# A change to a kernel

A Trainium2 kernel in Tile. Each change is traced through the code before it is run; then its result is given, and at the end why.

## The inputs

From the reference program:

~~~python
D_MODEL = 1024
BATCH = 1
SEQ = 128
DEPTH = 1
DEC_BATCH = 1
DEC_SEQ = 1024
PAST_LEN = 128
GRID_W = 64
POOL_GROUPS = 4
POOL_GROUP_WIDTH = 128
POOL_WIDTH = POOL_GROUPS * POOL_GROUP_WIDTH
POOL_WINDOWS = (2, 4, 8, 16)
LRU_WIDTH = D_MODEL
LRU_HEADS = 16
LRU_HEAD_DIM = LRU_WIDTH // LRU_HEADS
CONV_WIDTH = 4
CONV_LEFT = 2
LRU_C = 8.0
N_EXPERTS = 16
EXPERT_FF = 2048
CAPACITY_FACTOR = 2
N_MOD = 6
IN_WIDTH = POOL_WIDTH + LRU_WIDTH + 2 * D_MODEL
EPS = 1e-6
kernel_name = 'hybrid_pool_rglru_ecmoe_diffusion_step'
_drawn_inputs = setup_inputs
def setup_inputs(seed: int = 0) -> dict:
    key = jax.random.key(seed)
    ks = jax.random.split(key, 32)
    f32 = jnp.float32
    D, P, R, H, Dh, E, F = D_MODEL, POOL_WIDTH, LRU_WIDTH, LRU_HEADS, LRU_HEAD_DIM, N_EXPERTS, EXPERT_FF
    def nrm(k, shape, s):
        return jax.random.normal(k, shape, f32) * s
    a0 = jax.random.uniform(ks[19], (DEPTH, 2, R), f32, 0.9, 0.999)
    return {
        'x_prompt': nrm(ks[0], (BATCH, SEQ, D), 1.0),
        'x_sample': nrm(ks[1], (DEC_BATCH, DEC_SEQ, D), 1.0),
        'state_lru': nrm(ks[2], (DEC_BATCH, DEPTH, 2, R), 0.5),
        'c': nrm(ks[3], (DEC_BATCH, D), 1.0),
        'c_ctx': nrm(ks[4], (D,), 1.0),
        'norm1_g': 1.0 + nrm(ks[5], (DEPTH, D), 0.02),
        'norm2_g': 1.0 + nrm(ks[6], (DEPTH, D), 0.02),
        'final_g': 1.0 + nrm(ks[7], (D,), 0.02),
        'w_mod': nrm(ks[8], (DEPTH, D, N_MOD * D), 0.5 * D ** -0.5),
        'b_mod': nrm(ks[9], (DEPTH, N_MOD * D), 0.02),
        'w_in': nrm(ks[10], (DEPTH, D, IN_WIDTH), D ** -0.5),
        'pool_w': nrm(ks[11], (DEPTH, POOL_GROUPS, POOL_GROUP_WIDTH, POOL_GROUP_WIDTH), POOL_GROUP_WIDTH ** -0.5),
        'pool_scale': 1.0 + nrm(ks[12], (DEPTH, P), 0.02),
        'conv_w': nrm(ks[13], (DEPTH, CONV_WIDTH, R), CONV_WIDTH ** -0.5),
        'conv_b': nrm(ks[14], (DEPTH, R), 0.02),
        'lru_wr': nrm(ks[15], (DEPTH, 2, H, Dh, Dh), Dh ** -0.5),
        'lru_br': nrm(ks[16], (DEPTH, 2, R), 0.02),
        'lru_wi': nrm(ks[17], (DEPTH, 2, H, Dh, Dh), Dh ** -0.5),
        'lru_bi': nrm(ks[18], (DEPTH, 2, R), 0.02),
        'lru_lambda': jnp.log(a0) - jnp.log1p(-a0),
        'w_br_pool': nrm(ks[20], (DEPTH, P, D), P ** -0.5),
        'w_br_lru': nrm(ks[21], (DEPTH, R, D), R ** -0.5),
        'w_out': nrm(ks[22], (DEPTH, D, D), D ** -0.5),
        'router_w': nrm(ks[23], (DEPTH, D, E), D ** -0.5),
        'exp_w1': nrm(ks[24], (DEPTH, E, D, F), D ** -0.5),
        'exp_w3': nrm(ks[25], (DEPTH, E, D, F), D ** -0.5),
        'exp_w2': nrm(ks[26], (DEPTH, E, F, D), F ** -0.5),
    }
def setup_inputs(seed=0):
    import zlib
    import numpy as np
    out = dict(_drawn_inputs(seed))
    spreads = {}
    factors = {'state_lru': 6.698,
     'norm1_g': 3.91,
     'norm2_g': 8.0,
     'final_g': 7.812,
     'pool_scale': 8.0,
     'lru_br': 8.0,
     'lru_bi': 7.358,
     'conv_b': 3.486}
    for name, (base, spread) in spreads.items():
        noise = np.random.default_rng([zlib.crc32(name.encode()), seed]).standard_normal(out[name].shape)
        drawn = base * np.exp(spread * noise) if base else spread * noise
        out[name] = jnp.asarray(drawn.astype(out[name].dtype))
    for name, factor in factors.items():
        out[name] = (out[name] * factor).astype(out[name].dtype)
    return out
~~~

## The kernel

This version passes the check below. Parts that the changes do not touch are left out, as marked.

~~~python
from contextlib import ExitStack
import concourse.bass as bass
import concourse.tile as tile
from concourse import mybir
from concourse._compat import with_exitstack
from concourse.masks import make_identity
F32 = mybir.dt.float32
F32R = mybir.dt.float32r
BF16 = mybir.dt.bfloat16
I32 = mybir.dt.int32
U32 = mybir.dt.uint32
AF = mybir.ActivationFunctionType
OP = mybir.AluOpType
AX = mybir.AxisListType
PSUM = bass.MemoryType.PSUM
DRAM = bass.MemoryType.DRAM
P = 128
D = 1024
# ... lines 19 to 24 stand in the diff
NCH = T // CH
PW = 512
KP = PW // P
E = 16
FF = 2048
KF = FF // P
CAP = 128
PCAP = 16
S = CAP + PCAP
# ... lines 34 to 37 left out
GW = 64
WINDOWS = (2, 4, 8, 16)
@with_exitstack
def hybrid_step_kernel(ctx: ExitStack, tc: tile.TileContext, x_prompt, x_sample, state_lru, c, c_ctx,
# ... lines 42 to 45 left out
    V, A, G, PE, SY = nc.vector, nc.scalar, nc.gpsimd, nc.tensor, nc.sync
    def x_rows(i):
        return x_prompt[0] if i == 0 else x_sample[0, (i - 1) * P:i * P, :]
    const = ctx.enter_context(tc.tile_pool(name="const", bufs=1))
    dram = ctx.enter_context(tc.tile_pool(name="dram", bufs=1, space=DRAM))
    tpp = ctx.enter_context(tc.tile_pool(name="tpp", bufs=2, space=PSUM))
    ctx.enter_context(tc.manual_schedule())
    def tp_tile():
        return tpp.tile([P, 512], F32, name="tp")
# ... lines 55 to 58 left out
    rows_d = dram.tile([8, D], F32, name="rows_d")
    hn_d = dram.tile([SL, D], F32, name="hn_d")
    hp_d = dram.tile([SP, D], F32, name="hp_d")
    x3_d = dram.tile([SL, D], F32, name="x3_d")
# ... lines 63 to 65 left out
    big = p1.enter_context(tc.tile_pool(name="big", bufs=1))
    pst = ExitStack()
# ... lines 68 to 83 stand in the diff
    for nm, ap, n in (("state", state_lru, 16), ("bm", b_mod, 48), ("ps", pool_scale, 4)):
        IB[nm] = ofs
        G.dma_start(par_b[ofs:ofs + n], flat(ap, n))
        ofs += n
    n_b = ofs
    col_a = const.tile([P, P], F32, name="col_a")
    col_b = const.tile([P, P], F32, name="col_b")
# ... lines 91 to 101 left out
    def softplus():
        A.activation(l_a, lamc, AF.Abs)
        A.activation(l_e, l_a, AF.Exp, scale=-1.0)
        V.tensor_scalar(l_z, l_e, 2.0, None, op0=OP.add)
        V.reciprocal(l_z, l_z)
        V.tensor_tensor(l_z, l_e, l_z, op=OP.mult)
        V.tensor_tensor(l_q, l_z, l_z, op=OP.mult)
        V.tensor_scalar(l_a, l_q, 1.0 / 17.0, 1.0 / 15.0, op0=OP.mult, op1=OP.add)
        for n in (13, 11, 9, 7, 5, 3, 1):
            V.tensor_tensor(l_a, l_a, l_q, op=OP.mult)
            V.tensor_scalar(l_a, l_a, 1.0 / n, None, op0=OP.add)
        V.tensor_tensor(l_a, l_a, l_z, op=OP.mult)
        V.tensor_scalar(l_e, lamc, -1.0, 0.0, op0=OP.mult, op1=OP.max)
        V.scalar_tensor_tensor(l_a, l_a, 2.0, l_e, op0=OP.mult, op1=OP.add)
        V.tensor_scalar(pk, l_a, 8.0, None, op0=OP.mult)
        V.tensor_scalar(nk, l_a, -8.0, None, op0=OP.mult)
# ... lines 118 to 121 left out
        def go(s, which=(0, 1)):
# ... lines 123 to 133 left out
    modc = const.tile([P, 3, 2, 16], F32, name="modc")
    s1 = const.tile([P, 2, KD], F32, name="s1")
    modcol = const.tile([P, 8, KD], F32, name="modcol")
    st_c = const.tile([P, 2, KD], F32, name="st_c")
    ss1 = const.tile([P, NT], F32, name="ss1")
    ss2 = const.tile([P, NT], F32, name="ss2")
    ss3 = const.tile([P, NT], F32, name="ss3")
    rs1, go1 = rms(ss1, "a", NT)
# ... lines 142 to 150 stand in the diff
        h, l = hi, lo
        if len(sh) == 2:
            h = hi[:, :sh[0] * sh[1]].rearrange("p (a b) -> p a b", a=sh[0])
            l = lo[:, :sh[0] * sh[1]].rearrange("p (a b) -> p a b", a=sh[0])
        A.copy(h, raw)
        eng.tensor_tensor(l, raw, h.bitcast(F32), op=OP.subtract)
        return h, l
# ... lines 158 to 162 left out
        PE.matmul(out, whi, xhi, start=first, stop=False)
        PE.matmul(out, whi, xlo, start=False, stop=False)
        PE.matmul(out, wlo, xhi, start=False, stop=last)
    hn_hi = big.tile([P, KD, T], F32R, name="hn_hi", tag="H1")
    hn_lo = big.tile([P, KD, T], F32R, name="hn_lo", tag="H2")
    wm = w_mod[0]
    pmod = ExitStack()
    mrp = pmod.enter_context(tc.tile_pool(name="mrp", bufs=1, side="right"))
# ... lines 171 to 174 left out
        tv = t[:, :4 * na].rearrange("p (a r) -> p a r", r=4)
        bm = col_b[:, IB["bm"] + g * 16 + a0:IB["bm"] + g * 16 + a0 + na]
        mtmp = mrp.tile([P, na, 2], F32, name="mtmp", bufs=2)
        V.tensor_tensor(mtmp, tv[:, :, 0:2], bm[:, :, None].to_broadcast([P, na, 2]), op=OP.add)
        V.tensor_tensor(modc[:, g, :, a0:a0 + na].rearrange("p z a -> p a z"), tv[:, :, 2:4], mtmp, op=OP.add)
    seq = []
# ... lines 181 to 184 left out
    for j in range(2, 6):
        seq += [("g1", j), ("bp", j)]
    seq += [("g1", 6), ("g1", 7), ("bp", 6), ("bp", 7)]
# ... lines 188 to 196 stand in the diff
    need = []
    for i, (kind, j) in enumerate(seq):
        if kind == "m":
# ... lines 200 to 208 stand in the diff
            need.append((i, w[:, c0:c0 + P], KP if kind == "bp" else KD, P))
    raws, spl = {}, {}
    issued = [0]
    def issue(n):
# ... lines 213 to 219 stand in the diff
    def do_split(n):
# ... lines 221 to 231 stand in the diff
        hi, lo = w
        cs = slice(ch * CH, (ch + 1) * CH)
# ... lines 234 to 237 left out
    def dense(w, kt, xh, xl):
        a3 = acc_tile()
        for ch in range(NCH):
            dense_chunk(a3, w, kt, xh, xl, ch)
        return a3
    p0 = ExitStack()
    xsp = p0.enter_context(tc.tile_pool(name="xsp", bufs=1))
# ... lines 245 to 287 stand in the diff
                kk = 4 * h + k
# ... lines 289 to 383 stand in the diff
    p0.close()
    pst.close()
    psg = ExitStack()
    sgp = psg.enter_context(tc.tile_pool(name="sgp", bufs=2))
# ... lines 388 to 394 stand in the diff
    graw = lp.tile([P, 4, P], F32, name="graw")
    G.memset(graw, 0.0)
# ... lines 397 to 408 left out
        V.tensor_scalar(vc, vpad[:, 2:2 + LT], ca("cw", 16 + j), ca("cb", j), op0=OP.mult, op1=OP.add)
        for k, o in ((0, 0), (1, 1), (3, 3)):
            V.scalar_tensor_tensor(vc, vpad[:, o:o + LT], ca("cw", 8 * k + j), vc, op0=OP.mult, op1=OP.add)
# ... lines 412 to 414 left out
        G.tensor_tensor(vlo, vc, vhi.bitcast(F32), op=OP.subtract)
# ... lines 416 to 418 left out
        V.tensor_tensor(glo, graw, ghi.bitcast(F32), op=OP.subtract)
# ... lines 420 to 476 left out
    PADL = 16 * 80
    PADT = PADL + 144
    pool_sb = {}
    def pool_setup():
        dp = pdp.enter_context(tc.tile_pool(name="dp", bufs=1, reuse_waits="tile"))
# ... lines 482 to 484 left out
        pp = pool_sb["pool"] = ppk.enter_context(tc.tile_pool(name="pp", bufs=1, reuse_waits="tile"))
# ... lines 486 to 492 left out
        pool_sb["icp"] = icp = pp.tile([P, 4, P], F32, name="icp")
# ... lines 494 to 503 left out
        pool_sb["pwh"] = pp.tile([P, 4, P], F32R, name="pwh")
        pool_sb["pwl"] = pp.tile([P, 4, P], F32R, name="pwl")
    def pool_evac(g, a3):
        pp, ppad = pool_sb["pool"], pool_sb["pad"]
        lat = ppad[:, :PADL].rearrange("p (r c) -> p r c", c=80)[:, :, 8:8 + GW]
        pro = ppad[:, PADL + 8:PADL + 8 + SP]
        A.copy(pro, a3[:, 0, :SP])
# ... lines 511 to 516 stand in the diff
            nx = bufs[n % 2]
            l, r = (1, 0) if n == 0 else (1 << (n - 1), 1 << (n - 1))
            V.tensor_tensor(nx[:, a + l:b - r], cur[:, a:b - r - l], cur[:, a + l + r:b], op=OP.add)
            cur, a, b = nx, a + l, b - r
        pl = bufs[(g + 1) % 2][:, :T]
        cl = cur[:, :PADL].rearrange("p (r c) -> p r c", c=80)[:, :, 8:8 + GW]
        cp = cur[:, PADL + 8:PADL + 8 + SP]
        pll = pl[:, SP:].rearrange("p (r c) -> p r c", c=GW)
# ... lines 525 to 532 stand in the diff
            V.tensor_tensor(pwl, pwr, pwh.bitcast(F32), op=OP.subtract)
        ph = pp.tile([P, T], F32R, name="ph", tag="ph")
        plo = pp.tile([P, T], F32R, name="plo")
        V.tensor_copy(ph, pl)
        V.tensor_tensor(plo, pl, ph.bitcast(F32), op=OP.subtract)
        pool_sb[g] = (pl, ph, plo)
    def pool_mm(g):
        pl, ph, plo = pool_sb[g]
        a3 = acc_tile()
        for ch in range(NCH):
            cs = slice(ch * CH, (ch + 1) * CH)
            mm3(a3[:, ch, :CH], pool_sb["pwh"][:, g, :], pool_sb["pwl"][:, g, :], ph[:, cs], plo[:, cs], True, True)
        A.activation(pl.rearrange("p (a b) -> p a b", a=3), a3[:, :, :CH], AF.Copy, scale=cb("ps", g))
        V.tensor_copy(pool_sb["yh"][:, g, :], pl)
        G.tensor_tensor(pool_sb["yl"][:, g, :], pl, pool_sb["yh"][:, g, :].bitcast(F32), op=OP.subtract)
    mod_ps = {}
    def mod_block(q, h, w):
        t = mod_ps.setdefault(q, tp_tile() if h == 0 else None)
        hi, lo = w
        for k in range(4):
            kk = 4 * h + k
            PE.matmul(t[:, :256], cond[:, kk, :], hi[:, k, :], start=kk == 0, stop=False)
            PE.matmul(t[:, :256], cond[:, kk, :], lo[:, k, :], start=False, stop=kk == KD - 1)
        if h:
            mrow = mrp.tile([4, 256], F32, name="mrow", bufs=2)
# ... lines 558 to 576 stand in the diff
        sto = mrp.tile([64, P], F32, name="mr", bufs=1)[:16]
        A.copy(sto, t[:16, :P])
        SY.dma_start(new_state.rearrange("a b z (j q) -> (a b z j) q", q=P), sto)
# ... lines 580 to 584 left out
    late = []
# ... lines 586 to 591 left out
        a3 = dense(spl.pop(("g2", j)), KD, hn_hi, hn_lo)
# ... lines 593 to 602 left out
    for i in range(HEAD + 2, len(seq)):
# ... lines 604 to 610 left out
        if kind == "bl" and j == 0:
            mg_hi = pool_sb["dp"].tile([P, KD, T], F32R, name="mg_hi", tag="D")
# ... lines 613 to 619 stand in the diff
        if kind == "bp":
            a3 = dense(w, KP, pool_sb["yh"], pool_sb["yl"])
        elif kind == "bl":
            a3 = acc_tile()
            hi, lo = w
            parts = [(y_hi, (hi, lo)), (y_lo, (hi,))]
            for n, (y, ws) in enumerate(parts[::-1] if j == KD - 1 else parts):
                for ch in range(NCH):
                    cs = slice(ch * CH, (ch + 1) * CH)
# ... lines 629 to 632 left out
        else:
            a3 = dense(w, KD, hn_hi, hn_lo)
        for f in late:
            f()
        late = []
        if kind == "v":
            v_evac(a3)
            gates(j - 1)
            conv(j)
            do_split(i + 5)
# ... lines 643 to 649 stand in the diff
                scans(KD - 2)
                gates(KD - 1)
                do_split(i + 5)
                gates_rest(KD - 1)
            if j == 3:
                ppk.close()
                yhp = pyh.enter_context(tc.tile_pool(name="yhp", bufs=1, reuse_waits="tile"))
# ... lines 657 to 694 left out
    def row(r):
        return bass.AP(tensor=rows_d.tensor, offset=rows_d.offset + r * D, ap=[[0, P], [1, D]])
    pyh.close()
    wop = pyh.enter_context(tc.tile_pool(name="wop", bufs=1, reuse_waits="tile"))
# ... lines 699 to 733 left out
    acc2 = pw.enter_context(tc.tile_pool(name="acc2", bufs=6, space=PSUM, reuse_waits="tile"))
    g1r, mrows = [wo_g[:, KD * D:(KD + 1) * D].bitcast(F32), wop.tile([P, D], F32, name="g1r1")], {}
    for z in range(2):
        G.dma_start(g1r[z], row(z))
    x2s = {}
    for i in (1, 2):
        x2s[i] = sgp.tile([P, T], F32, name="sg")[:, :D]
# ... lines 741 to 745 left out
    route = ctx.enter_context(tc.tile_pool(name="route", bufs=1, side="right"))
    x2p = route.tile([P, D], F32, name="x2p")
    lg = route.tile([P, NT, E], F32, name="lg")
# ... lines 749 to 752 left out
    lgi = route.tile([P, E], I32, name="lgi")
# ... lines 754 to 766 left out
    rk = prk.enter_context(tc.tile_pool(name="rk", bufs=1, side="right", reuse_waits="tile"))
    ptk = ExitStack()
    tk = ptk.enter_context(tc.tile_pool(name="tk", bufs=2, side="right", reuse_waits="tile"))
# ... lines 770 to 789 left out
        mrows[z] = [tk.tile([P, D], F32, name=f"s2r{z}", bufs=1),
                    tk.tile([P, D], F32, name="t2r", bufs=1) if z else rk.tile([P, D], F32, name="t2r0", tag="arow")]
# ... lines 792 to 797 left out
        x2s[8] = tk.tile([P, D], F32, name="x2l", tag="s2r0", bufs=1)
# ... lines 799 to 802 left out
        hs = slice(h * 512, (h + 1) * 512)
# ... lines 804 to 809 left out
        ks = range(KD)
# ... lines 811 to 828 left out
        PE.matmul(out, xhi, whi, start=first, stop=False)
        PE.matmul(out, xlo, whi, start=False, stop=False)
        PE.matmul(out, xhi, wlo, start=False, stop=last)
    hns, hts, lts = {}, {}, {}
    def norm2_a(i):
        hns[i] = tk.tile([P, D], F32, name="hn", bufs=2)
        A.activation(hns[i], x2s[i], AF.Square, accum_out=ss2[:, i:i + 1])
# ... lines 836 to 870 left out
        V.tensor_reduce(m, l, axis=AX.X, op=OP.max)
# ... lines 872 to 875 left out
        V.tensor_reduce(m, l, axis=AX.X, op=OP.add)
# ... lines 877 to 880 left out
    wins = rk.tile([P, 8, 7], F32, name="wins")
    rank = rk.tile([P, 8], F32, name="rank")
    upto = route.tile([P, P], BF16, name="upto")
    ones = route.tile([P, P], BF16, name="ones")
# ... lines 885 to 887 left out
    def constants():
        G.iota(iof, pattern=[[1, P]], base=1, channel_multiplier=0, allow_small_or_imprecise_dtypes=True)
        G.iota(iop, pattern=[[0, 1]], base=1, channel_multiplier=1, allow_small_or_imprecise_dtypes=True)
# ... lines 891 to 897 stand in the diff
            for j in range(8):
                G.memset(bits[:, n, j:j + 1], j << (27 - 3 * n))
        G.memset(th, 0.0)
        G.memset(met, 1.0)
        V.tensor_scalar(tri, iof, iop, None, op0=OP.is_lt)
        V.tensor_scalar(upto, iof, iop, None, op0=OP.is_ge)
# ... lines 904 to 909 left out
    arow = None
    def first_row(a, b):
        nonlocal arow
        if a == 0:
            arow = rk.tile([P, SL], F32, name="arow")
        t = tp_tile()
        for i in range(a, b):
# ... lines 917 to 937 stand in the diff
        G.tensor_copy(p[:, :, :, 0], l)
        G.tensor_tensor(r, l, p[:, :, :, 0], op=OP.subtract)
# ... lines 940 to 955 left out
    def list_make(pool, e, hot):
        t = tp_tile()
        for i in range(8):
# ... lines 959 to 967 stand in the diff
        V.tensor_tensor(lgv[:, e:e + 1], c[:, 0:1], c[:, 6:7], op=OP.add)
    pval = route.tile([E, PCAP], F32, name="pval")
    pidx = route.tile([E, PCAP], U32, name="pidx")
# ... lines 971 to 973 left out
    pa_ = rk.tile([E, P], F32, name="pa")
# ... lines 975 to 1000 left out
        V.tensor_scalar(pgf, pgf, 1.0, None, op0=OP.add)
    def part_ranks(i0, i1, a, b, c):
        for i in range(i0, i1):
            first_rank(i, a, b, c)
# ... lines 1005 to 1042 left out
    ew = pe.enter_context(tc.tile_pool(name="ew", bufs=1, reuse_waits="tile"))
    chunks = []
    for e in range(E):
        for fb in range(4):
# ... lines 1047 to 1052 left out
    NC = len(chunks)
    RB, HB, AH, GQ, GH = 5, 6, 4, 1, 1
    M0 = 3
# ... lines 1056 to 1065 stand in the diff
            hl[n] = (ew.tile([P, 8, 256], F32R, name="hi", bufs=HB), ew.tile([P, 8, 256], BF16, name="lo", bufs=HB))
            A.copy(hl[n][0], raw[n])
    def split_lo(n, m=6):
        if 0 <= n < NC:
            hi, lo = hl[n]
            r = raw.pop(n)
# ... lines 1072 to 1080 stand in the diff
            split_hi(nxt[0])
            nxt[0] += 1
            while nxt[1] < nxt[0] - lag:
                split_lo(nxt[1], m)
                nxt[1] += 1
    def x_fetch(src, idx, tag="xg"):
        xg = ew.tile([P, D], F32, name="xg", tag=tag, bufs=2 if tag == "rows" else 1)
        G.indirect_dma_start(out=xg, out_offset=None, in_=src,
                             in_offset=bass.IndirectOffsetOnAxis(ap=idx, axis=0))
        return xg
# ... lines 1091 to 1125 stand in the diff
    def search():
        for n in range(10):
            V.tensor_tensor(cand, bits[:, n, :, None].to_broadcast([P, 8, E]),
# ... lines 1129 to 1141 left out
        V.tensor_tensor(gt, l8, tb, op=OP.is_gt)
        V.tensor_tensor(eq, l8, tb, op=OP.is_equal)
# ... lines 1144 to 1155 left out
        V.scalar_tensor_tensor(stb, stb, float(CAP), stb, op0=OP.is_le, op1=OP.mult)
        V.tensor_tensor(slo, sta, stb, op=OP.add)
        yield
    g2r = ep.tile([P, D], F32, name="g2r")
# ... lines 1160 to 1165 left out
    xps = {}
    def prompt_cols(g, pg):
        xps[g] = ep.tile([P, KD, P], F32, name="xp", tag="xp")
# ... lines 1169 to 1175 left out
    def x_parts(xf, eng=G):
        x2 = ep.tile([P, KD, 2 * S], F32R, name="x2")
        xb = ep.tile([P, KD, S], BF16, name="xb")
# ... lines 1179 to 1182 left out
    def first_x(xg):
        x2 = ep.tile([P, KD, 2 * S], F32R, name="x2")
        xb = ep.tile([P, KD, S], BF16, name="xb")
# ... lines 1186 to 1200 stand in the diff
    def products(ws, x2, xb, first, last, step=None):
        for a, w, k0 in ws:
# ... lines 1203 to 1218 left out
        return acc3.tile([P, 2, 512], F32, name="ac")
# ... lines 1220 to 1227 left out
        G.indirect_dma_start(out=x3_d[:, :], out_offset=bass.IndirectOffsetOnAxis(ap=lgi[:, e:e + 1], axis=0),
                             in_=rows, in_offset=None, compute_op=OP.add)
    sq4 = ep.tile([P, 8, 3], F32, name="sq4")
    last = {}
# ... lines 1232 to 1239 left out
        cs = slice(d0 * P, d1 * P)
# ... lines 1241 to 1253 left out
        cs = slice(d0 * P, d1 * P)
# ... lines 1255 to 1269 left out
        G.indirect_dma_start(out=x3_d.rearrange("r (h d) -> (r h) d", h=2),
                             out_offset=bass.IndirectOffsetOnAxis(ap=lgi2, axis=0),
                             in_=rows, in_offset=None, compute_op=OP.add)
# ... lines 1273 to 1287 left out
    def finish_prompt(g):
# ... lines 1289 to 1302 left out
        for h in range(2):
            hs = slice(h * 512, (h + 1) * 512)
            t = tp_tile()
            PE.matmul(t, oh, pr[:, hs], start=True, stop=True)
# ... lines 1307 to 1314 stand in the diff
    for e in range(E):
        x2, xb = X.pop(e)
# ... lines 1317 to 1319 left out
        for fb in range(4):
            hs = []
            for w in range(2):
                h = ep.tile([P, 4, S], F32, name=f"h{w}")
                for q in range(0, 2, GQ):
# ... lines 1325 to 1328 left out
                    for i in range(GQ):
                        sums(aa[i], h[:, 2 * (q + i):2 * (q + i) + 2])
                        base += 1
                        if (e, fb, w, q + i) == (0, 3, 1, 0):
                            for _ in find:
                                pass
                            hot = list_hot(ep, V, 1, slo[:, :, 1])
                        if (fb, w, q + i) != (3, 1, 1):
                            ahead(base + AH, M0 if e == 0 else 6)
# ... lines 1338 to 1343 stand in the diff
                if prev is not None and fb == 0 and w == 0:
                    finish(*prev)
                    prev = None
# ... lines 1347 to 1353 stand in the diff
                if e == 7 and (fb, w) == (3, 1):
                    prompt_cols(1, pgr)
# ... lines 1356 to 1367 left out
        ot = ep.tile([P, KD, S], F32, name="ot")
        if e % 8 == 0:
            yps[e // 8] = ep.tile([P, KD, P], F32, name="yps")
# ... lines 1371 to 1415 left out
        o = ew.tile([P, 8, 256], F32R, name="hi", bufs=HB).rearrange("p a b -> p (a b)")[:, :D].bitcast(F32)
# ... lines 1417 to 1447 left out
    junk = ew.tile([P, 8, 256], F32R, name="hi", bufs=HB).rearrange("p a b -> p (a b)")[:, :D].bitcast(F32)
    A.activation(junk, x2p, AF.Square, accum_out=ss3[:, 0:1])
# ... lines 1450 to 1457 left out
def kernel(**inputs):
# ... lines 1459 to 1465 left out
    for name in _INS:
        a = _np.ascontiguousarray(inputs[name])
        arrays[f"in_{name}_dram"] = a
        args.append(nc.dram_tensor(f"in_{name}_dram", a.shape, _mybir.dt.from_np(a.dtype), kind="ExternalInput").ap())
    for i, (shape, dtype) in enumerate(_OUTS):
        dt = _mybir.dt.from_np(_np.dtype(dtype))
        args.append(nc.dram_tensor(f"out_{i}_dram", shape, dt, kind="ExternalOutput").ap())
# ... lines 1473 to 1476 left out
~~~

## The check

Each version is built for the chip and then run in the instruction-level simulator with its race detector on. The run must end, and the outputs must be finite and agree with the reference within bounds. A version can fail by a data race, a semaphore race, a deadlock, NaN or inf, wrong values, a read of memory that it has not written, or a refusal by the build. The simulator fills memory that was never written with NaN and refuses most reads of bytes that still belong to an earlier tile. Tile gives a tile its slot at its first write; tiles of one tag take their slots in the order in which the code first writes them, while other ready work may be reordered; a deadlock over slots is found when the kernel is built.

## Change 1, to the kernel above

~~~diff
--- before.py
+++ after.py
@@ -19,6 +19,12 @@
 KD = D // P
 SP = 128
 SL = 1024
+NGT = 2
+G0, G1, GX, G2 = 3, 8, 9, 15
+FL, FM = 0, 0
+AG = (0, 6, 8, 10, 12, 14)
+DP = (1, 3, 5, 7)
+GM = range(12, 22)
 T = SP + SL
 NT = T // P
 CH = 384
@@ -68,16 +74,17 @@
     ini = pst.enter_context(tc.tile_pool(name="ini", bufs=1))
     ident = const.tile([P, P], F32, name="ident")
     make_identity(nc, ident)
+    zer = ini.tile([P, P], F32, name="zer")
+    V.memset(zer, 0.0)
     par_a = ini.tile([P, P], F32, name="par_a")
     par_b = ini.tile([P, P], F32, name="par_b")
     def flat(ap, n):
         return bass.AP(tensor=ap.tensor, offset=ap.offset, ap=[[P, n], [1, P]])
     IA, ofs = {}, 0
-    for nm, ap, n in (("c", c, 8), ("ctx", c_ctx, 8), ("n1", norm1_g, 8), ("n2", norm2_g, 8),
-                                     ("cw", conv_w, 32), ("cb", conv_b, 8), ("br", lru_br, 16),
-                                     ("bi", lru_bi, 16), ("lam", lru_lambda, 16)):
+    for nm, ap, n in (("n1", norm1_g, 8), ("n2", norm2_g, 8), ("cw", conv_w, 32), ("cb", conv_b, 8),
+                      ("br", lru_br, 16), ("bi", lru_bi, 16), ("lam", lru_lambda, 16)):
         IA[nm] = ofs
-        (A if nm in ("c", "ctx", "n1", "n2") else G).dma_start(par_a[ofs:ofs + n], flat(ap, n))
+        (A if nm in ("n1", "n2", "cb") else G).dma_start(par_a[ofs:ofs + n], flat(ap, n))
         ofs += n
     n_a = ofs
     IB, ofs = {}, 0
@@ -142,9 +149,11 @@
     rs2, go2 = rms(ss2, "b", NT)
     rs3, go3 = rms(ss3, "c", NT)
     pa = ExitStack()
-    acc = pa.enter_context(tc.tile_pool(name="acc", bufs=2, space=PSUM))
+    acc = pa.enter_context(tc.tile_pool(name="acc", bufs=1, space=PSUM))
+    turn = [0]
     def acc_tile():
-        return acc.tile([P, 3, 512], F32, name="a3")
+        turn[0] += 1
+        return acc.tile([P, 3, 512], F32, name="a3", tag=f"a3{(turn[0] + 1) % 2}")
     def split(raw, to=None, eng=V):
         hi, lo = to if to else [wp.tile([P, 1024], F32R, name=n) for n in ("hi", "lo")]
         sh = list(raw.shape[1:])
@@ -188,9 +197,9 @@
     full = [("v", 0), ("v", 1), ("g2", 0), ("g2", 1)]
     for n, jb in enumerate(seq[4:]):
         full.append(jb)
-        if n < 32:
+        if n < 32 - 2 * NGT:
             full.append(("m", n))
-    head = [("a", n) for n in range(8)] + [("v", 0), ("v", 1)] + [("a", n) for n in range(8, 16)]
+    head = [("a", n) for n in range(4)] + [("v", 0), ("v", 1)] + [("a", n) for n in range(4, 16)]
     seq = head + full[2:] + [("bl", j) for j in range(8)]
     HEAD, AR = len(head), 6
     first = {"v": 512, "p": 0, "g1": 1536, "g2": 2560, "bp": 0, "bl": 0}
@@ -200,9 +209,9 @@
             q, h = divmod(j, 2)
             need.append((i, wm[h * 512:(h + 1) * 512, 2048 + q * 256:2048 + (q + 1) * 256], 4, 256))
         elif kind == "a":
-            g, k = divmod(j, 8)
-            need.append((i, wm[k * P:(k + 1) * P, :2 * D].rearrange("p (z f) -> p z f", z=2)
-                         [:, :, g * 512:(g + 1) * 512], 2, 512))
+            g, h = divmod(j, 4)
+            need.append((i, wm[2 * h * P:2 * (h + 1) * P, :2 * D].rearrange("(k p) (z f) -> p k z f", p=P, z=2)
+                         [:, :, :, g * 256:(g + 1) * 256], 2, 512))
         else:
             w = w_br_pool[0] if kind == "bp" else w_br_lru[0] if kind == "bl" else w_in[0]
             c0 = first[kind] + j * P
@@ -213,7 +222,11 @@
         while issued[0] < min(n, len(need)):
             i, w, kt, nc_ = need[issued[0]]
             v = raw_tile(i)[:, :kt * nc_].rearrange("p (k f) -> p k f", k=kt)
-            SY.dma_start(v, w if seq[i][0] == "a" else w.rearrange("(k p) f -> p k f", p=P))
+            if seq[i][0] == "a":
+                for k in range(2):
+                    SY.dma_start(v[:, k].rearrange("p (z f) -> p z f", z=2), w[:, k])
+            else:
+                SY.dma_start(v, w.rearrange("(k p) f -> p k f", p=P))
             raws[i] = v
             issued[0] += 1
     done_split = [0]
@@ -221,11 +234,11 @@
         while done_split[0] < min(n, len(seq)):
             i = done_split[0]
             issue(i + 1)
-            if i < 8 and i % 2:
+            if seq[i][0] == "a" and seq[i][1] in DP:
                 spl[seq[i]] = raws.pop(i)
             else:
-                spl[seq[i]] = split(raws.pop(i), vsp[seq[i][1]] if seq[i] in head[8:10] else None,
-                                    G if seq[i][0] == "a" and i % 2 else V)
+                spl[seq[i]] = split(raws.pop(i), vsp[seq[i][1]] if seq[i] in head[4:6] else None,
+                                    G if (seq[i][0] == "a" and seq[i][1] in AG) or seq[i] == ("v", 1) or (seq[i][0] == "m" and seq[i][1] in GM) else V)
             done_split[0] += 1
             issue(i + (AR if i + AR < HEAD else 3))
     def dense_chunk(a3, w, kt, xh, xl, ch, hook=None):
@@ -245,43 +258,34 @@
     xs = xsp.tile([P, NT + 3, D], F32, name="xs")
     junk = xsp.tile([P, D], F32, name="junk")
     vsp = [[xsp.tile([P, 1024], F32R, name=f"v{n}{j}") for n in ("h", "l")] for j in range(2)]
+    SY.dma_start(junk[:KD, :P], flat(c_ctx, KD))
+    SY.dma_start(junk[KD:2 * KD, :P], flat(c, KD))
     for i in range(NT):
         SY.dma_start(xs[:, i + 3, :], x_rows(i))
     issue(AR)
-    def sq1(g):
-        for i in range(3 * g, 3 * g + 3):
+    def sq1(a, b):
+        for i in range(a, b):
             A.activation(junk, xs[:, i + 3, :], AF.Square, accum_out=ss1[:, i:i + 1])
     def norm1(g):
         for i in range(3 * g, 3 * g + 3):
             V.tensor_scalar(xs[:, i + 3, :], xs[:, i + 3, :], rs1[:, i:i + 1], None, op0=OP.mult)
-    zer = ini.tile([P, P], F32, name="zer")
-    G.memset(zer, 0.0)
     cond = mrp.tile([P, KD, P], F32R, name="cond")
     for k in range(KD):
         V.tensor_copy(cond[:, k, :], zer)
-    sq1(0)
-    sq1(1)
-    go1(slice(0, 6))
-    norm1(0)
-    norm1(1)
-    tpa = tp_tile()
-    PE.transpose(tpa[:, :n_a], par_a[:n_a], ident[:n_a, :n_a])
-    A.copy(col_a[:, :n_a], tpa[:, :n_a])
-    tpb = tp_tile()
-    PE.transpose(tpb[:, :n_b], par_b[:n_b], ident[:n_b, :n_b])
-    V.tensor_copy(col_b[:, :n_b], tpb[:, :n_b])
     sil = mrp.tile([P, 2, KD], F32, name="sil")
-    A.activation(sil[:, 0, :], col_a[:, IA["ctx"]:IA["ctx"] + KD], AF.Silu)
-    A.activation(sil[:, 1, :], col_a[:, IA["c"]:IA["c"] + KD], AF.Silu)
-    sil4 = mrp.tile([P, KD, 4], F32, name="sil4")
-    G.memset(sil4, 0.0)
+    sil4 = const.tile([P, KD, 4], F32, name="sil4")
+    V.memset(sil4, 0.0)
+    tpc = tp_tile()
+    PE.transpose(tpc[:, :2 * KD], junk[:2 * KD, :P], ident[:2 * KD, :2 * KD])
+    A.activation(sil, tpc[:, :2 * KD].rearrange("p (z k) -> p z k", z=2), AF.Silu)
+    A.activation(sil4[:, 0, :1], zer[:, :1], AF.Sqrt)
     for z in range(2):
         V.tensor_copy(cond[:, :, z], sil[:, z, :])
         V.tensor_copy(sil4[:, :, z], sil[:, z, :])
     for z in range(2):
         V.tensor_tensor(cond[:, :, 2 + z], sil[:, z, :], cond[:, :, z].bitcast(F32), op=OP.subtract)
     xv = xs[:, :NT].rearrange("p i d -> p (i d)").rearrange("p (g k t) -> p k g t", g=3, k=KD)
-    def x_cols1(g, h):
+    def x_cols1(g, h, eng):
         t = acc_tile()
         for i in range(3):
             for k in range(4):
@@ -289,95 +293,154 @@
                 PE.transpose(t[:, i, k * P:(k + 1) * P], xs[:, 3 * g + 3 + i, kk * P:(kk + 1) * P], ident)
         o = xv[:, 4 * h:4 * h + 4, g].rearrange("p k (i t) -> p i k t", i=3)
         v = t.rearrange("p i (k t) -> p i k t", k=4)
-        if h:
+        if eng is A:
             A.copy(o, v)
         else:
             V.tensor_copy(o, v)
+    def params():
+        tpa = tp_tile()
+        PE.transpose(tpa[:, :n_a], par_a[:n_a], ident[:n_a, :n_a])
+        V.tensor_copy(col_a[:, :n_a], tpa[:, :n_a])
+        tpb = tp_tile()
+        PE.transpose(tpb[:, :n_b], par_b[:n_b], ident[:n_b, :n_b])
+        V.tensor_copy(col_b[:, :n_b], tpb[:, :n_b])
     def hn_cols(k):
         for x, z in ((xv[:, k, 0, :SP], 0), (xv[:, k, 0, SP:], 1), (xv[:, k, 1:], 1)):
             V.tensor_scalar(x, x, s1[:, z, k:k + 1], modc[:, 0, z, k:k + 1], op0=OP.mult, op1=OP.add)
         A.copy(hn_hi[:, k, :].rearrange("p (g t) -> p g t", g=3), xv[:, k])
+    def hn_first(k):
+        for g in range(3):
+            for x, z in (((xv[:, k, 0, :SP], 0), (xv[:, k, 0, SP:], 1)), ((xv[:, k, 1:], 1),), ())[g]:
+                V.tensor_scalar(x, x, s1[:, z, k:k + 1], modc[:, 0, z, k:k + 1], op0=OP.mult, op1=OP.add)
+            A.copy(hn_hi[:, k, g * CH:(g + 1) * CH], xv[:, k, g])
+        for g in range(3):
+            cs = slice(g * CH, (g + 1) * CH)
+            V.tensor_tensor(hn_lo[:, k, cs], xv[:, k, g], hn_hi[:, k, cs].bitcast(F32), op=OP.subtract)
     def hn_low(k):
-        (G if k % 4 == 3 else V).tensor_tensor(
+        (G if k == 3 else V).tensor_tensor(
             hn_lo[:, k, :].rearrange("p (g t) -> p g t", g=3), xv[:, k],
             hn_hi[:, k, :].bitcast(F32).rearrange("p (g t) -> p g t", g=3), op=OP.subtract)
     mps = {}
-    def mod_first(g, k):
-        if k == 0:
-            mps[g] = [tp_tile(), tp_tile()]
-        w = spl.pop(("a", 8 * g + k))
-        if g == 0 and k % 2:
-            for z in range(2):
-                PE.matmul(mps[g][z][:4], sil4[:, k, :], w[:, z, :], start=False, stop=k == KD - 1)
-            return
-        hi, lo = w
-        for w in (hi, lo):
-            for z in range(2):
-                PE.matmul(mps[g][z][:4], cond[:, k, :4], w[:, z, :], start=w is hi and k == 0, stop=w is lo and k == KD - 1)
-    def mod_second(g):
-        mrow = xsp.tile([P, D], F32, name="mrow1", tag="junk")[:4].rearrange("p (z f) -> p z f", z=2)
-        A.copy(mrow[:, 0, :], mps[g][0][:4])
-        V.tensor_copy(mrow[:, 1, :], mps[g][1][:4])
+    sum4 = mrp.tile([4, 2], F32, name="sum4")
+    V.tensor_tensor(sum4, ident[:4, :2], ident[:4, 2:4], op=OP.add)
+    def mod_first(n):
+        q, h = divmod(n, 4)
+        t = mps.setdefault(q, None)
+        if t is None:
+            t = mps[q] = tp_tile()
+        w = spl.pop(("a", n))
+        fresh = n % 4 == (1 if q == 0 else 0)
+        last = n % 4 == (0 if n == 99 else 3)
+        for i in range(2):
+            k = 2 * h + i
+            if n in DP:
+                PE.matmul(t[:4], sil4[:, k, :], w[:, i, :], start=fresh and i == 0, stop=last and i == 1)
+            else:
+                for a in range(2):
+                    PE.matmul(t[:4], cond[:, k, :4], w[a][:, i, :], start=fresh and i == a == 0, stop=last and i == a == 1)
+    mrow1 = {}
+    def mod_low(q):
+        mrow1[q] = xsp.tile([P, D], F32, name="mrow1", tag="junk")[:4, :512]
+        A.copy(mrow1[q][:, :256], mps[q][:4, :256])
+        (A.copy if q else V.tensor_copy)(mrow1[q][:, 256:], mps[q][:4, 256:])
+    def mod_second(q):
         t = tp_tile()
-        for a in range(8):
-            PE.transpose(t[:, 4 * a:4 * a + 4], mrow[:, a // 4, (a % 4) * P:(a % 4 + 1) * P], ident[:4, :4])
-        tv = t[:, :32].rearrange("p (b a r) -> p b a r", b=2, r=4)
-        for b in range(2):
-            bm = col_b[:, IB["bm"] + 8 * b + 4 * g:IB["bm"] + 8 * b + 4 * g + 4]
-            mtmp = mrp.tile([P, 4, 2], F32, name="mtmp1", bufs=2)
-            V.tensor_tensor(mtmp, tv[:, b, :, 0:2], bm[:, :, None].to_broadcast([P, 4, 2]), op=OP.add)
-            V.tensor_tensor(modc[:, 0, :, 8 * b + 4 * g:8 * b + 4 * g + 4].rearrange("p z a -> p a z"),
-                            tv[:, b, :, 2:4], mtmp, op=OP.add)
-        for z in range(2):
-            V.scalar_tensor_tensor(s1[:, z, 4 * g:4 * g + 4], modc[:, 0, z, 8 + 4 * g:12 + 4 * g], 1.0,
-                                   col_a[:, IA["n1"] + 4 * g:IA["n1"] + 4 * g + 4], op0=OP.add, op1=OP.mult)
+        for a in range(4):
+            PE.matmul(t[:, 2 * a:2 * a + 2], mrow1[q][:, a * P:(a + 1) * P], sum4, start=True, stop=True)
+        k = slice(2 * q, 2 * q + 2)
+        bm = col_b[:, IB["bm"]:IB["bm"] + 16].rearrange("p (b a) -> p b a", b=2)[:, :, k, None]
+        m = modc[:, 0].rearrange("p z (b a) -> p b a z", b=2)
+        V.tensor_tensor(m[:, :, k], t[:, :8].rearrange("p (b a z) -> p b a z", b=2, z=2),
+                        bm.to_broadcast([P, 2, 2, 2]), op=OP.add)
+        V.scalar_tensor_tensor(s1[:, :, k].rearrange("p z a -> p a z"), m[:, 1, k], 1.0,
+                               col_a[:, IA["n1"] + 2 * q:IA["n1"] + 2 * q + 2, None].to_broadcast([P, 2, 2]),
+                               op0=OP.add, op1=OP.mult)
     def dense_v(j, k):
         hi, lo = spl["v", j]
         for ch in range(NCH):
             cs = slice(ch * CH, (ch + 1) * CH)
             mm3(va[j][:, ch, :CH], hi[:, k, :], lo[:, k, :], hn_hi[:, k, cs], hn_lo[:, k, cs], k == 0, k == KD - 1)
-    sq1(2)
+    sq1(0, 3)
+    go1(slice(0, 3))
+    norm1(0)
+    sq1(3, 6)
+    go1(slice(3, 6))
+    norm1(1)
+    x_cols1(0, 0, A)
+    sq1(6, 7)
+    x_cols1(0, 1, V)
+    sq1(7, 9)
     go1(slice(6, 9))
-    x_cols1(0, 0)
-    x_cols1(0, 1)
+    do_split(1)
+    params()
+    norm1(2)
+    x_cols1(1, 0, A)
+    x_cols1(1, 1, A)
     do_split(2)
-    norm1(2)
-    x_cols1(1, 0)
-    x_cols1(1, 1)
+    mod_first(1)
+    mod_first(0)
+    do_split(3)
+    x_cols1(2, 0, V)
+    x_cols1(2, 1, A)
     do_split(4)
-    mod_first(0, 0)
-    mod_first(0, 1)
-    x_cols1(2, 0)
-    x_cols1(2, 1)
-    for k in range(2, KD):
-        do_split(min(2 * k + 1, 9))
-        mod_first(0, k)
+    mod_first(2)
+    mod_first(3)
+    do_split(6)
+    mod_low(0)
+    do_split(7)
     mod_second(0)
+    mod_first(4)
+    do_split(9)
+    mod_first(5)
+    turn[0] += FL
     va = [acc_tile(), acc_tile()]
-    hn_cols(0)
+    hn_first(0)
+    for j in range(2):
+        dense_v(j, 0)
     hn_cols(1)
-    hn_low(0)
     do_split(10)
-    done = 0
-    for k in range(KD):
-        if k == 3:
-            mod_second(1)
-            hn_cols(4)
-        elif k != 2 and k + 2 < KD:
-            hn_cols(k + 2)
-        if k == 3:
-            hn_cols(5)
-        if k + 1 < KD:
-            hn_low(k + 1)
-        m = (2, 5, 8)[min(k, 2)]
-        do_split(10 + m)
-        for j in range(2):
-            dense_v(j, k)
-        while done < m:
-            mod_first(1, done)
-            done += 1
-        if k == 5:
-            softplus()
+    hn_low(1)
+    mod_first(6)
+    mod_first(7)
+    for q in range(4):
+        k = 2 * q
+        m = 4 * q + 8
+        if q:
+            for n in {1: (8, 9), 2: (12, 13, 14, 15), 3: ()}[q]:
+                mod_first(n)
+            if q == 2:
+                mod_low(3)
+            if q > 1:
+                pass
+            dense_v(0, k)
+            if q == 2:
+                mod_second(3)
+            dense_v(1, k)
+            if q == 2:
+                hn_first(6)
+                hn_cols(7)
+                hn_low(7)
+            if q == 1:
+                do_split(12)
+                hn_low(k + 1)
+                mod_first(10)
+                mod_first(11)
+        if q == 0:
+            do_split(14)
+            mod_low(1)
+        elif q == 1:
+            do_split(18)
+            mod_low(2)
+        else:
+            do_split(HEAD + 2)
+        dense_v(0, k + 1)
+        if q < 2:
+            mod_second(q + 1)
+        dense_v(1, k + 1)
+        if q < 2:
+            hn_first(k + 2)
+            hn_cols(k + 3)
+    softplus()
     do_split(HEAD + 2)
     spl.pop(("v", 0))
     spl.pop(("v", 1))
@@ -388,7 +451,7 @@
     lw = ExitStack()
     lqp = lw.enter_context(tc.tile_pool(name="lqp", bufs=1))
     lt = lw.enter_context(tc.tile_pool(name="lt", bufs=1))
-    lp = lw.enter_context(tc.tile_pool(name="lp", bufs=1))
+    lp = lw.enter_context(tc.tile_pool(name="lp", bufs=1, reuse_waits="tile"))
     vpad = lp.tile([P, LW], F32, name="vpad")
     for a, b in ((0, 2), (LL, LL + 2), (1156, LW)):
         G.memset(vpad[:, a:b], 0.0)
@@ -511,6 +574,8 @@
         A.copy(lat[:, 0:4], a3[:, 0, SP:CH].rearrange("p (r c) -> p r c", c=GW))
         for q in range(2):
             A.copy(lat[:, 4 + 6 * q:10 + 6 * q], a3[:, 1 + q, :CH].rearrange("p (r c) -> p r c", c=GW))
+        if g:
+            pool_mm(g - 1)
         cur, a, b = ppad, 0, PADT
         bufs = [pp.tile([P, PADT], F32, name=f"pw{i}") for i in range(2)]
         for n in range(g + 1):
@@ -525,8 +590,8 @@
         icb = pool_sb["icl"][:, g, None, :].to_broadcast([P, 16, GW])
         V.tensor_tensor(pll, cl, icb, op=OP.mult)
         V.tensor_tensor(pll, pll, lat, op=OP.subtract)
-        V.tensor_tensor(pl[:, :SP], cp, pool_sb["icp"][:, g, :], op=OP.mult)
-        V.tensor_tensor(pl[:, :SP], pl[:, :SP], pro, op=OP.subtract)
+        G.tensor_tensor(pl[:, :SP], cp, pool_sb["icp"][:, g, :], op=OP.mult)
+        G.tensor_tensor(pl[:, :SP], pl[:, :SP], pro, op=OP.subtract)
         if g == 0:
             pwr, pwh, pwl = (pool_sb[n] for n in ("pwr", "pwh", "pwl"))
             V.tensor_copy(pwh, pwr)
@@ -558,19 +623,24 @@
             A.copy(mrow, t[:4, :256])
             later.append([5, lambda: mod_cols(1 + q // 8, 2 * (q % 8), 2, mrow)])
     def mod_rows():
+        V.memset(modcol[:, 6:], 0.0)
         for z in range(2):
             V.tensor_copy(modcol[:, z, :], modc[:, 1, z, :8])
             V.scalar_tensor_tensor(modcol[:, 2 + z, :], modc[:, 2, z, :8], 1.0, col_a[:, IA["n2"]:IA["n2"] + KD],
                                    op0=OP.add, op1=OP.mult)
             V.tensor_copy(modcol[:, 4 + z, :], modc[:, 1, z, 8:])
-            V.tensor_copy(modcol[:, 6 + z, :], modc[:, 2, z, 8:])
+            if NGT < 4:
+                V.tensor_copy(modcol[:, 6 + z, :8 - 2 * NGT], modc[:, 2, z, 8:16 - 2 * NGT])
         later.append([2, mod_rows_out])
     def mod_rows_out():
         t = tp_tile()
         PE.transpose(t[:64, :P], modcol.rearrange("p a b -> p (a b)"), ident)
         mr = mrp.tile([64, P], F32, name="mr", bufs=1)
         A.copy(mr, t[:64, :P])
-        SY.dma_start(rows_d.rearrange("r (j q) -> (r j) q", q=P), mr)
+        SY.dma_start(rows_d[:6].rearrange("r (j q) -> (r j) q", q=P), mr[:48])
+        for z in range(2):
+            if NGT < 4:
+                SY.dma_start(rows_d[6 + z].rearrange("(j q) -> j q", q=P)[:8 - 2 * NGT], mr[48 + 8 * z:56 + 8 * z - 2 * NGT])
     def states():
         t = tp_tile()
         PE.transpose(t[:16, :P], st_c.rearrange("p a b -> p (a b)"), ident)
@@ -613,7 +683,7 @@
             mg_lo = big.tile([P, KD, T], F32R, name="mg_lo", tag="H2")
         if kind == "m":
             mod_block(j // 2, j % 2, spl.pop((kind, j)))
-            if j == 31:
+            if j == 31 - 2 * NGT:
                 later.append([5, mod_rows])
             continue
         w = spl.pop((kind, j))
@@ -643,7 +713,8 @@
             gates_rest(j - 1)
         elif kind == "p":
             pool_evac(j, a3)
-            late.append(lambda j=j: pool_mm(j))
+            if j == KP - 1:
+                late.append(lambda: pool_mm(KP - 1))
         elif kind == "g1":
             g1s[j] = gate_evac(a3)
             if j == 0:
@@ -891,7 +962,8 @@
         G.memset(ones, 1.0)
         G.memset(one16, 1.0)
         G.memset(wins, 0.0)
-        G.memset(wins[:, :, 6:7], 1.0)
+        G.memset(wins[:, :7, 6:7], 1.0 + P)
+        G.memset(wins[:, 7:, 6:7], 1.0)
         G.memset(ready, 1.0)
         G.iota(tile1, pattern=[[P, 8]], base=-1, channel_multiplier=0, allow_small_or_imprecise_dtypes=True)
         for n in range(10):
@@ -917,21 +989,24 @@
             PE.matmul(t[:, (i - a) * P:(i - a + 1) * P], first_tiles[0][:, i - a, :], ident, start=True, stop=True)
         A.copy(arow[:, a * P:b * P], t[:, :(b - a) * P])
     def last_rank():
-        beat = rk.tile([P, 7, P], BF16, name="beat")
-        V.tensor_tensor(beat, arow[:, None, 7 * P:].to_broadcast([P, 7, P]), lg[:, 1:8, 0:1].to_broadcast([P, 7, P]),
-                        op=OP.is_gt)
-        V.tensor_reduce(wins[:, :7, 5], beat, axis=AX.X, op=OP.add)
-    def first_rank(i, a, b, c):
+        beat = first_rank(7, 0, 8, 1)
+        t = tp_tile()
+        for i in range(7):
+            PE.matmul(t[:, i:i + 1], beat[:, i * P:(i + 1) * P], ones[:, 0:1], start=True, stop=True)
+        V.tensor_reduce(rank, wins, axis=AX.X, op=OP.add)
+        V.tensor_tensor(rank[:, :7], rank[:, :7], t[:, :7], op=OP.subtract)
+    def first_rank(i, a, b, c, which=(0, 1, 2)):
         m = lg[:, 1 + i, 0:1]
         beat = rk.tile([P, SL], BF16, name="beat")
-        for x, y, op, n in ((a, min(b, i), OP.is_ge, 0), (max(a, i), b, OP.is_gt, c)):
-            if x < y:
+        for w, x, y, op, n in ((0, a, min(b, i), OP.is_ge, 0), (1, max(a, i), b, OP.is_gt, c)):
+            if x < y and w in which:
                 xy = slice(x * P, y * P)
                 V.tensor_scalar(beat[:, xy], arow[:, xy], m, 0.0, op0=op, op1=OP.add, accum_out=wins[:, i, n:n + 1])
-        if a <= i < b:
+        if a <= i < b and 2 in which:
             s = slice(i * P, (i + 1) * P)
             V.scalar_tensor_tensor(beat[:, s], arow[:, s], m, tri, op0=OP.is_equal, op1=OP.mult,
                                    accum_out=wins[:, i, 3:4])
+        return beat
     vres = rk.tile([P, 8, E], F32, name="vr")
     def value_parts(a, b):
         l, r, p = lg[:, 1 + a:1 + b, :], vres[:, a:b], parts[:, a:b]
@@ -959,9 +1034,9 @@
             PE.matmul(t[:, :5], hot[:, i, :], parts[:, i, e, :], start=i == 0, stop=i == 7)
         c = pool.tile([P, 8], F32, name="lc", bufs=1)
         V.tensor_copy(c[:, :5], t[:, :5])
-        V.scalar_tensor_tensor(c[:, 5:6], c[:, 4:5], float(P), c[:, 3:4], op0=OP.mult, op1=OP.add)
-        V.tensor_copy(lgi[:, e:e + 1], c[:, 5:6])
+        V.scalar_tensor_tensor(lgi[:, e:e + 1], c[:, 4:5], float(P), c[:, 3:4], op0=OP.mult, op1=OP.add)
         if e == E - 1:
+            V.scalar_tensor_tensor(c[:, 5:6], c[:, 4:5], float(P), c[:, 3:4], op0=OP.mult, op1=OP.add)
             V.tensor_scalar(lgi2, c[:, 5:6], 2.0, None, op0=OP.mult)
             V.tensor_scalar(tile1, tile1, c[:, 5:6], -1.0, op0=OP.subtract, op1=OP.mult)
         V.tensor_tensor(c[:, 6:7], c[:, 1:2], c[:, 2:3], op=OP.add)
@@ -1056,10 +1131,10 @@
     LM, XC, XP = 0, 4, 5
     SKIP = ((0, 0, 0), (1, 0, 0), (2, 0, 0))
     raw, hl, x3s = {}, {}, {}
-    def load_chunk(n):
+    def load_chunk(n, eng=SY):
         if n < NC:
             r = ew.tile([P, 8, 256], F32, name="raw", bufs=RB)
-            SY.dma_start(r, chunks[n].rearrange("(k p) f -> p k f", p=P))
+            eng.dma_start(r, chunks[n].rearrange("(k p) f -> p k f", p=P))
             raw[n] = r
     def split_hi(n):
         if n < NC:
@@ -1072,9 +1147,24 @@
             if m:
                 V.tensor_tensor(lo[:, :m], r[:, :m], hi[:, :m].bitcast(F32), op=OP.subtract)
             G.tensor_tensor(lo[:, m:], r[:, m:], hi[:, m:].bitcast(F32), op=OP.subtract)
-            load_chunk(n + RB)
-    for n in range(RB):
-        load_chunk(n)
+            if n >= 2:
+                load_chunk(n + RB)
+    acc3 = pe.enter_context(tc.tile_pool(name="acc3", bufs=3, space=PSUM, reuse_waits="tile"))
+    gate2 = []
+    load_chunk(0)
+    for j in range(4 - NGT, 4):
+        if j == 5 - NGT:
+            SY.dma_start(x3_d[7 * P:, :], x2s[8])
+        gate2.append(ew.tile([P, 8, 256], F32R, name="hi", bufs=HB).bitcast(F32))
+        SY.dma_start(gate2[-1], wm[:, 5 * D + j * 256:5 * D + (j + 1) * 256].rearrange("(k p) f -> p k f", p=P))
+    gp = acc3.tile([P, 2, 512], F32, name="ac")
+    gdone = [0]
+    def gate2_to(n):
+        for i in range(gdone[0], n):
+            j, k = divmod(i + (4 - NGT) * KD, KD)
+            PE.matmul(gp[:4, j // 2, (j % 2) * 256:(j % 2 + 1) * 256], sil4[:, k, :], gate2[j - 4 + NGT][:, k, :],
+                      start=k == 0, stop=k == KD - 1)
+        gdone[0] = n
     nxt = [0, 0]
     def ahead(n, m=6, lag=1):
         while nxt[0] < min(n, NC + 1):
@@ -1091,35 +1181,39 @@
     norm2_a(8)
     router_a(8)
     router_b(8)
+    gate2_to(G0)
     G.tensor_tensor(hns[8], x2s[8], mrows[1][0], op=OP.mult)
     part_ranks(0, 4, 6, 7, 4)
     go2(slice(8, 9), (0,))
     A.activation(ready[:, 0:1], ready[:, 1:2], AF.Exp)
+    first_rank(6, 0, 7, 1, (0,))
     go2(slice(8, 9), (1,))
-    part_ranks(4, 6, 6, 7, 4)
-    part_ranks(6, 7, 0, 7, 1)
     router_c(8)
+    A.activation(hns[8][:, :512], hns[8][:, :512], AF.Copy, scale=rs2[:, 8:9])
     affinities_a(8, 9)
     pg = x_fetch(hp_d[:, :], pgi[:, 0:1], "rows")
-    A.activation(hns[8], hns[8], AF.Copy, scale=rs2[:, 8:9])
+    A.activation(hns[8][:, 512:], hns[8][:, 512:], AF.Copy, scale=rs2[:, 8:9])
     affinities_b(8, 9)
     first_cols(7, 8)
+    part_ranks(4, 6, 6, 7, 4)
+    first_rank(6, 0, 7, 1, (1, 2))
     first_row(7, 8)
-    G.tensor_tensor(hns[8], hns[8], mrows[1][1], op=OP.add)
+    gate2_to(G1)
+    for h in range(2):
+        hs = slice(h * 512, (h + 1) * 512)
+        G.tensor_tensor(hns[8][:, hs], hns[8][:, hs], mrows[1][1][:, hs], op=OP.add)
     SY.dma_start(hn_d[7 * P:, :], hns[8])
+    load_chunk(1)
     value_parts(6, 8)
     last_rank()
-    part_ranks(7, 8, 0, 8, 1)
-    V.tensor_reduce(rank, wins, axis=AX.X, op=OP.add)
+    gate2_to(GX)
     hot = list_hot(rk, V, 0, rank)
     list_make(rk, 0, hot)
     xg = x_fetch(hn_d[:, :], lgi[:, 0:1])
-    SY.dma_start(x3_d[7 * P:, :], x2s[8])
     ahead(1, 6, 0)
     ptk.close()
     prk.close()
     ep = pe.enter_context(tc.tile_pool(name="ep", bufs=1, reuse_waits="tile"))
-    acc3 = pe.enter_context(tc.tile_pool(name="acc3", bufs=3, space=PSUM))
     l8 = lg[:, 1:, :]
     cand = ep.tile([P, 8, E], I32, name="cand")
     msk = ep.tile([P, 7, 8, E], BF16, name="msk")
@@ -1186,15 +1280,22 @@
         def parts_of(x, ks, a, b, eng):
             A.copy(x2[:, ks, a:b], x)
             eng.tensor_tensor(x2[:, ks, S + a:S + b], x, x2[:, ks, a:b].bitcast(F32), op=OP.subtract)
-            A.copy(xb[:, ks, a:b], x)
-        parts_of(xps[0][:, :, :PCAP], slice(0, KD), CAP, S, G)
+            return lambda: A.copy(xb[:, ks, a:b], x)
+        parts_of(xps[0][:, :, :PCAP], slice(0, KD), CAP, S, G)()
+        for n in range(2, RB + 2):
+            load_chunk(n, A if n <= RB else SY)
         next(find)
-        ahead(2, 6, 0)
+        ahead(2, 6, 1)
+        low = []
         for h in range(2):
             t = tp_tile()
             for k in range(4):
                 PE.transpose(t[:, k * P:(k + 1) * P], xg[:, (4 * h + k) * P:(4 * h + k + 1) * P], ident)
-            parts_of(t.rearrange("p (a b) -> p a b", a=4), slice(4 * h, 4 * h + 4), 0, CAP, V)
+            if h:
+                gate2_to(NGT * KD)
+            low.append(parts_of(t.rearrange("p (a b) -> p a b", a=4), slice(4 * h, 4 * h + 4), 0, CAP, V))
+        for f in low:
+            f()
         ahead(4, 6, 0)
         return x2, xb
     yps = {}
@@ -1307,8 +1408,14 @@
             V.tensor_tensor(x2p[:, hs], x2p[:, hs], t, op=OP.add)
     find = search()
     prompt_cols(0, pg)
+    brow = ep.tile([P, KD, P], F32, name="yps")[:2].rearrange("p a b -> p (a b)")
+    A.dma_start(brow, bass.AP(tensor=b_mod.tensor, offset=b_mod.offset + 5 * D, ap=[[0, 2], [1, D]]))
+    gate2_to(G2)
     X = {0: first_x(xg)}
-    A.dma_start(g2r, row(7))
+    grow = ep.tile([P, KD, S], F32, name="ot")[:2].rearrange("p a b -> p (a b)")[:, :D]
+    gs = slice((4 - NGT) * 256, D)
+    V.tensor_tensor(grow[:, gs], gp[:2].rearrange("p a b -> p (a b)")[:, gs], brow[:, gs], op=OP.add)
+    SY.dma_start(rows_d[6:, gs], grow[:, gs])
     fetched = {}
     base = 0
     prev = None
@@ -1338,6 +1445,8 @@
                 hs.append(h)
                 if w == 0:
                     A.activation(h, h, AF.Silu)
+                if (e, fb, w) == (0, 0, 1):
+                    A.dma_start(g2r, row(7))
                 if fb == 1 and w == 0 and 0 < e < E - 1:
                     list_make(ep, e + 1, hot)
                     fetched = x_fetch(hn_d[:, :], lgi[:, e + 1:e + 2])
@@ -1347,7 +1456,7 @@
                     if e == 8:
                         fp = finish_prompt(0)
                         next(fp)
-                if e == 8 and (fb, w) in ((1, 0), (1, 1)):
+                if e == 8 and (fb, w) in ((2, 0), (2, 1)):
                     next(fp, None)
                 if e == 7 and (fb, w) == (2, 0):
                     pgr = x_fetch(hp_d[:, :], pgi[:, 1:2], "rows")
~~~

### Trace

**Step 1. Hunks in order, no judgement.**
- Constants NGT=2, G0/G1/GX/G2, FL=FM=0, AG, DP, GM.
- `zer` is moved and set by V. `par_a` loses the rows of c and c_ctx, so n_a is 104.
- `acc` becomes bufs=1 with tags a30/a31 by `turn`.
- `full` emits m blocks only for n < 28. `head` is a0..a3, v0, v1, a4..a15. Block "a" is [P,2,512], with two DMAs each.
- `do_split` keeps the DP blocks raw and changes G/V choices.
- c and c_ctx rows go through `junk`. `sil` is read from a PSUM transpose. `sil4` moves to `const`.
- New are `hn_first`, `sum4`, `mod_low`, `mod_second(q)`, and the phase that fills hn_hi, hn_lo and va.
- `lp` gets reuse_waits. `pool_mm(g-1)` moves into `pool_evac`. Two ops go to G.
- `modcol` and `rows_d` rows 6 and 7 are written in part.
- `wins` column 6 is 1+P for seven tiles. `last_rank` uses PE sums, and `lgi` is written directly.
- `gate2`/`gp` matmuls, `brow`, `grow`, later chunk loads, acc3 opened earlier, a later `g2r` load, and `finish_prompt` moved.

**Step 2. PSUM space and tags.** `acc` held 2 slots of 3 banks. It now holds tags a30 and a31 with one 3-bank slot each, still 6, and `tpp` has 2, for 8 in all. The first call sets turn to 1, so the tag index is 0. The six `x_cols1` calls take 0,1,0,1,0,1, `turn[0] += FL` adds 0, and `va` takes 0 and 1. Both remain distinct and live together.

**Step 3. Is sil fed properly?** `junk[:8]` receives c_ctx and `junk[8:16]` receives c, both [8,128]. The transpose with ident[:16,:16] gives [128,16], and "(z k)" makes z=0 the context. The later Square writes to `junk` are ordered by Tile after that read. The Sqrt into `sil4[:, 0, :1]` reads `zer`, giving 0, and the V copy then overwrites the element. All of sil4 is set by `V.memset(sil4, 0.0)`.

**Step 4. Modulation sums.** For q=0 the order is mod_first(1), (0), (2), (3). `fresh` holds at n%4==1, so the start flag falls on n=1, i=0. Block 0 follows with start False, and `last` falls on n=3, i=1. For q=1 the start is n=4 and the end n=7. The Trainium skill's PSUM page says a start clears the bits of the whole bank; each group has its own tp tile, so no other open group is hit.

Rows of block n are 256h to 256h+255, and columns are 256q of each z half, matching `k = 2 * h + i`. sum4 is ident[:4,:2] plus ident[:4,2:4], whose rows are (1,0),(0,1),(1,0),(0,1), so it adds row z and row 2+z. With a=0,1 the b=0 half and a=2,3 the b=1 half, `t[:, :8]` as "(b a z)" agrees. The indices close.

**Step 5. Slots of mrow1 and tp.** mod_low(0) comes after sq1(7,9), the last use of `junk`. The sequence is low 0, second 0, low 1, second 1, low 2, second 2, low 3, second 3. One junk slot serves it. At most one mps tile and one short tp tile are live.

**Step 6. Could the splits starve?** do_split(14) makes a8 to a11 before mod_first(8): four hi/lo pairs outstanding. The bufs of `wp` stand in left-out lines. The main sequence asks for `do_split(i + 5)`, which after w is popped holds entries i+1 to i+4, four as well. Nothing printed shows a shortage.

**Step 7. Who writes hn_hi and hn_lo for each k?** `dense_v(j, k)` reads `hn_hi[:, k, cs], hn_lo[:, k, cs]` for k=0..7. Only `hn_first(k)` and `hn_low(k)` write hn_lo; `hn_cols(k)` writes just xv and hn_hi. The calls by hand:
- Before the loop: hn_first(0), dense_v(.,0), hn_cols(1), hn_low(1).
- q=0, k=0: `if q:` is skipped. dense_v(0,1), mod_second(1), dense_v(1,1), hn_first(2), hn_cols(3).
- q=1, k=2: mod_first(8), (9), then dense_v(.,2). `if q == 1:` runs hn_low(k+1)=hn_low(3), then mod_first(10), (11). Later come dense_v(0,3), mod_second(2), dense_v(1,3), hn_first(4), hn_cols(5).
- q=2, k=4: mod_first(12..15), mod_low(3), dense_v(0,4), mod_second(3), dense_v(1,4), then hn_first(6), hn_cols(7), hn_low(7). `if q == 1:` is false. The else branch runs do_split(HEAD+2), then dense_v(0,5) and dense_v(1,5).
- q=3, k=6: dense_v(.,6), dense_v(.,7).

hn_lo is thus written for k = 0, 1, 2, 3, 4, 6, 7. Slice 5 has hn_cols(5) but no hn_low(5).

**Step 8. Might something else fill hn_lo[:, 5, :]?** `hn_low(k + 1)` is the only call with a variable index, and it sits under `if q == 1:`, where k is 2. `hn_first(6)` writes index 6 only. The writers address `hn_lo[:, k, ...]` with exactly one k. `hn_lo` has no memset in the printed lines, and the whole phase from `va` to `softplus()` is printed without a gap. The earlier kernel covered it with `hn_low(k + 1)` for each k below 7.

So `PE.matmul(out, whi, xlo, ...)` inside mm3 for k=5, ch=0, j=0 streams [128,384] of hn_lo that nobody wrote. `big` is opened early and hn_lo is the first tile shown in tag H2, so the bytes are fresh NaN. Tile orders reads after writes that exist; it cannot supply an absent one. The later `dense(..., hn_hi, hn_lo)` calls read the same slice.

**Step 9. Other places, briefly.**
- wins: PE sums over partitions of `beat` count, for each element of tile i, how often tile 7 fails to beat it; P minus that count is the number of wins. Column 6 of 1+P less the sum equals 1 plus the wins. `first_rank(7, 0, 8, 1)` writes every beat column: ge over 0..6, and the diagonal.
- gate2: NGT*KD is 16 matmuls with j=2,3, so `gp[:4, 1, 0:512]` is used. With k==0 starting j=3 the bits of the bank are cleared, but group j=2 is already complete and its data stays. `grow` reads gs = 512:1024, the written half.
- rows_d rows 6,7: columns 0..511 come from mr rows 48..51 and 56..59, and the rest from grow. `A.dma_start(g2r, row(7))` is issued after both. Row 7 built by hand in `row` has the same DRAM tensor as before.
- Chunks 0, 1 and 2..6 are each loaded once, since `if n >= 2` starts reloading at 7.

None of these is met before step 7.

**Step 10. Weighing.** The missing hn_low(5) is met in the first projection phase on every schedule, with no order or timing that avoids it. The unseen wp count is only possible trouble. The forecast is a read of never-written SBUF, hn_lo[:, 5, :], by the k=5 matmuls of dense_v.

Verdict before the run: it reads memory that it has not written, or goes out of bounds (chance of passing: 3 in 100).

### Result

The version read memory that it had not written, or went out of bounds.

~~~text
RuntimeError: Attempt to read data for sbuf tensor hn_lo_129 (id: 35) accessed memory that's uninitialized
~~~

## Trying a fix

Steps 7 and 8 of the trace found this fault. The tensor `hn_lo_129` of the message is the `hn_lo` tile, and its unwritten part is slice 5, read by `dense_v(0, 5)`. A repair has to supply `hn_low(5)` after `hn_cols(5)` and before that read.

~~~diff
--- before.py
+++ after.py
@@ -418,4 +418,5 @@
             dense_v(1, k)
             if q == 2:
+                hn_low(5)
                 hn_first(6)
                 hn_cols(7)
~~~

With the patch `hn_lo` is written for all eight k, each before its `dense_v`, and `hn_low(5)` reads `xv` and `hn_hi` slices already finished by `hn_cols(5)`. It is one Vector instruction with no new tile, so no slot count or space total moves. The remaining risk is a second fault that the early stop hid, in the later ranking, `gate2` or pool hunks, some of whose surroundings are left out. That risk is smaller than the chance of a pass. Chance of passing: 85 in 100.

The patched version passed the check.

The pass confirms that the missing `hn_low(5)` was the fault and that no later one stops the check; the patched version was not run on a chip. The patch cures: slice 5 gets its real residuals, with no order beyond what those need. No part of the change is given up. The call could also stand in the empty `if q > 1:` branch, guarded by `q == 2`. No hunk was tested alone.

## Why change 1 failed

The deciding rule is the check's own: a matmul's read of bytes never written is refused. Tile's ordering does not help, since it can only place a read after a write that exists. Before the change, `hn_low(0)` and then `hn_low(k + 1)` for every k below 7 wrote all eight slices.

By the code, a chip would be harmed too (not run): the k=5 matmuls would add products of leftover bytes to the sums.

The trace in hindsight. The forecast was right, and by the true cause. Steps 7 and 8 decided it, and both hold: the first lists the writers trip by trip, the second rules out any other. Step 6 rested on left-out lines, the bufs of `wp`, and said so. The failing run already settled that doubt: a deadlock over slots is found when the kernel is built, and that version was built and reached the simulator. The patched version keeps the same splits and passed. The same pass covers the `acc` tags, the `wins` arithmetic and the `gate2` sums of steps 2 and 9, in the simulator only.

To carry over. When a uniform loop over slices is unrolled into hand-placed calls, list for each slice index every call that writes each of the paired buffers, here `hn_hi` and `hn_lo`, before that index is first read.
